# A change to a kernel

A Trainium2 kernel in raw Bass. Each change is traced through the code before it is run; then its result is given, and at the end why.

## The inputs

From the reference program:

~~~python
D_MODEL = 1024
BATCH = 1
SEQ = 256
DEPTH = 2
GRID_W = 64
HEAD_DIM = 64
NA_HEADS = (D_MODEL // 2) // HEAD_DIM
GQA_Q_HEADS = (D_MODEL // 2) // HEAD_DIM
GQA_KV_HEADS = GQA_Q_HEADS // 4
NA_KH_MAX = 8
NA_KW = 16
ROPE_THETA = 10000.0
Q_BLOCK = 128
NA_WIDTH = NA_HEADS * HEAD_DIM
GQA_WIDTH = GQA_Q_HEADS * HEAD_DIM
KV_WIDTH = GQA_KV_HEADS * HEAD_DIM
MIX_WIDTH = NA_WIDTH + GQA_WIDTH
IN_SPLITS = [NA_WIDTH, NA_WIDTH, NA_WIDTH, GQA_WIDTH, KV_WIDTH, KV_WIDTH]
IN_WIDTH = sum(IN_SPLITS)
IN_SPLIT_POINTS = [int(p) for p in np.cumsum(IN_SPLITS)[:-1]]
MEM_LEN = 256
MEM_HEADS = 4
MEM_HEAD_DIM = 128
MEM_WIDTH = MEM_HEADS * MEM_HEAD_DIM
D_FF = ((8 * D_MODEL // 3 + 127) // 128) * 128
CONV_W = 3
EPS = 1e-6
NEG_INF = -1e30
SSD_HEADS = 16
SSD_HEAD_DIM = 64
SSD_WIDTH = SSD_HEADS * SSD_HEAD_DIM
SSD_GROUPS = 4
SSD_STATE = 128
CONV_K = 4
SSD_CHUNK = 128
CONV_DIM = SSD_WIDTH + 2 * SSD_GROUPS * SSD_STATE
ATT_HEADS = 16
ATT_HEAD_DIM = 64
BAND_BLOCK = 128
def setup_inputs(seed=0):
    out = dict(first_inputs(seed))
    for name, value in second_inputs(seed + 1).items():
        if name != "x":
            out[name + "_2"] = value
    return out
def setup_inputs(seed=0):
    import zlib
    import numpy as np
    out = dict(_drawn_inputs(seed))
    spreads = {}
    factors = {'norm_mix': 4.271,
     'gqa_q_norm': 8.0,
     'gqa_k_norm': 8.0,
     'norm_mem_q': 8.0,
     'norm_mem_kv': 7.56,
     'ffn1_norm_2': 4.058,
     'd_skip_2': 37.256,
     'ssd_norm_2': 12.816,
     'q_norm_2': 22.08,
     'k_norm_2': 77.141,
     'ffn2_norm_2': 5.913,
     'conv_b_2': 3.253,
     'dt_bias_2': 2.711,
     'a_log_2': 3.3}
    for name, (base, spread) in spreads.items():
        noise = np.random.default_rng([zlib.crc32(name.encode()), seed]).standard_normal(out[name].shape)
        drawn = base * np.exp(spread * noise) if base else spread * noise
        out[name] = __import__('jax').numpy.asarray(drawn.astype(out[name].dtype))
    for name, factor in factors.items():
        out[name] = (out[name] * factor).astype(out[name].dtype)
    return out
~~~

## The kernel

This version passes the check below. Parts that the changes do not touch are left out, as marked.

~~~python
from contextlib import ExitStack
import numpy as np
import concourse.bass as bass
from concourse import mybir
F32 = mybir.dt.float32
FR = mybir.dt.float32r
I32 = mybir.dt.int32
ALU = mybir.AluOpType
ACT = mybir.ActivationFunctionType
AX = mybir.AxisListType
DEPTH = 2
S = 256
# ... lines 13 to 37 left out
    def then_inc(self, sig, *keys):
        sig.n += sig.step
        for k in keys:
            sig.at[k] = sig.n
        if self.ins is not None:
            self.ins.then_inc(sig.sem, sig.step)
# ... lines 44 to 47 left out
    def wait_ge(self, sig, key=None):
        if self.eng is None:
            return
        v = sig.n if key is None else sig.at[key]
        if v > self.reached.get(sig.name, 0):
            self.reached[sig.name] = v
            self.eng.wait_ge(sig.sem, v)
# ... lines 55 to 68 left out
    def tt(self, o, a, b, op):
        return Issued(self.eng and self.eng.tensor_tensor(o, a, b, op))
# ... lines 71 to 90 left out
class Steps:
    def __init__(self, gen, rate=0.0):
        self.gen, self.rate, self.owed = gen, rate, 0.0
    def beat(self, rate=None):
        self.owed += self.rate if rate is None else rate
        while self.owed >= 0.999:
            self.owed -= 1
            next(self.gen, None)
    def rest(self):
        for _ in self.gen:
            pass
def build(nc, x, xt, mem, memt, wts, wdt, bias, par, cst, gf, out):
    with ExitStack() as ctx:
        def sb(name, shape, dt=F32):
            return ctx.enter_context(nc.sbuf_tensor(name, shape, dt))
        X = sb("X", [128, 2, 1024])
# ... lines 107 to 110 left out
        GX = sb("GX", [128, 2, FF, S], FR)
        GH, GL = GX[:, 0, :, :], GX[:, 1, :, :]
# ... lines 113 to 115 left out
        TMP = sb("TMP", [128, 5144])
        SQ = sb("SQ", [128, 4, 256])
# ... lines 118 to 130 left out
        rows = nc.dram_tensor("rows", (DEPTH, 16 * S), F32, kind="Internal").ap()
# ... lines 132 to 144 left out
        rows_out = signal("rows_out", 16)
        bias_in, dt_in, stored = (signal(n, 16) for n in ("bias_in", "dt_in", "stored"))
        tile, summed, spread, scored, turned, weighed, ssd = (
            signal(n) for n in ("tile", "summed", "spread", "scored", "turned", "weighed", "ssd"))
        hi, ahi, squared, aout, exped, ready = (
            signal(n) for n in ("hi", "ahi", "squared", "aout", "exped", "ready"))
        lo, alo, xnew, dout, small, added, made = (
# ... lines 152 to 159 left out
        BANK, HALF = {}, {}
        SIDES = [(HH, HL, 0), (GH, GL, 14)]
        WHOLE = tuple(range(7))
        WT, SCB, TRB, OB, STB = (0, 1, 2), (3, 4), (5,), (6,), (7,)
# ... lines 164 to 170 left out
        def bank(key):
            return PS[BANK[key]]
# ... lines 173 to 180 left out
        def G(side, m):
            if side and m >= 14:
                return HH[:, m - 14, :], HL[:, m - 14, :]
            return GH[:, m, :], GL[:, m, :]
        def G2(side, m):
            if side and m >= 14:
                a, b = HH[:, m - 14:m - 12, :], HL[:, m - 14:m - 12, :]
# ... lines 188 to 202 stand in the diff
        def rot_q(t):
            return TMP[:, 3584 + t * 512:4096 + t * 512]
        def rot_k(t):
            return TMP[:, 4608 + t * 128:4736 + t * 128]
        def rot_tmp(t):
            return TMP[:, 4864 + t * 128:4992 + t * 128]
        def rot_sq(t):
            return SQ.rearrange("p k s -> p (k s)")[:, t * 512:t * 512 + 512]
        def band_t(i):
            return TMP[:, 3584 + i % 6 * 256:3840 + i % 6 * 256]
        def sq_t(i):
            return TMP[:, i % 4 * 256:i % 4 * 256 + 256]
        def dec_t(h):
            return TMP[:, 1024 + h % 4 * 512:1536 + h % 4 * 512]
# ... lines 217 to 225 left out
        def sq_wide(t):
            return TMP[:, t * 512:t * 512 + 512]
        def y_sq(m):
            return sq_t(m)
        def junk(i):
            return TMP[:, 3072 + i % 2 * 512:3584 + i % 2 * 512]
        def gate_t(t):
            return TMP[:, t * 512:t * 512 + 512]
        def pair_t(n):
            o = (1024, 1536, 2048, 2560, 4096, 4608)[n // 2 % 6] + n % 2 * 256
            return TMP[:, o:o + 256]
# ... lines 237 to 240 left out
        NA_RATES = [3, 3, 3] + [1, 1, 0] * 3 + [1, 1, 1]
        NA_PARTS = [3, 3, 3] + [1, 1, 1] + [1, 2, 1] * 2 + [1, 1, 1]
        GQA_RATES = [1, 1, 1] + [1, 1, 0] * 4
# ... lines 244 to 252 stand in the diff
            return j if j < 4 else j + 8 if j < 8 else j - 4
        SSD_RATE = 1.5
        def turn_at(n):
# ... lines 256 to 266 left out
        XG = TMP[:, 0:8]
        XT = TMP[:, 8:2056].rearrange("p (k s) -> p k s", k=KD)
        MEMT = M[:, 8192:10240].rearrange("p (t d) -> p t d", t=2)
        RBM = SQ[:, 1, :]
# ... lines 271 to 331 left out
        def mem_heads(L):
            hs = []
            for h in range(4):
                hs.append(dict(q=[MQ[:, h, t * 128:t * 128 + 128] for t in range(2)], k=[MK[:, h, :]] * 2,
# ... lines 336 to 340 left out
        def dil_heads(L):
            hs = []
            for h in range(16):
                p0, m = 64 * (h % 2), h // 2
                hs.append(dict(q=[Q2[p0:p0 + 64, m, t * 128:t * 128 + 128] for t in range(2)],
                               k=[K2[p0:p0 + 64, m, 0:128], K2[p0:p0 + 64, m, :]],
                               scale=[SCL[:, t, 2 * place(m) + h % 2:2 * place(m) + h % 2 + 1] for t in range(2)],
                               bias=cc(C_LC, 384),
                               v=[V2[:, t, h * 64:h * 64 + 64] for t in range(2)], dst=m,
                               q_by=(aout, ("qkt", L, 0 if m < 4 else 3, m % 4 // 2)),
                               k_by=(aout, ("qkt", L, 1 + m // 4, m % 4 // 2)), v_by=("v2", L, h // 8),
                               scale_by=("scl", L, m // 4)))
            return hs
# ... lines 354 to 359 stand in the diff
            return keys_of(widths, t)
        def probs_of(widths, a):
# ... lines 362 to 364 left out
        def pe_program(e):
            holds, order, at = {}, list(range(8)), [0]
            def take(key, allowed):
                b = next(x for x in order if x in allowed)
                order.remove(b)
                order.append(b)
                old = holds.get(b)
                for by in (aout, dout, alo, xnew, made, joined):
                    if old in by.at:
                        e.wait_ge(by, old)
                holds[b], BANK[key] = key, b
                return PS[b]
            def low_of(key):
                return glo if key[0] == "g" else alo
            def turn_x(st, c, by, allowed=WHOLE):
                for k in (4 * c, 4 * c + 2):
                    ps = take(("xt", st, k // 2), allowed)
                    for i in range(4):
                        t, f = i % 2, k + i // 2
                        e.wait_ge(*by(c, t))
                        src = X[:, t, f * 128:f * 128 + 128]
# ... lines 386 to 407 left out
            def fm_four(keys, acts, st, by, allowed=WHOLE, over=None):
                ps = []
                HALF[keys[0], 0] = at[0] // 8
                for part in range(2):
                    for n in range(4):
# ... lines 413 to 419 left out
                        if opening:
                            piece, h = PARTS[at[0] // 4], at[0] // 8
                            for i in range(4 * part, 4 * part + 4):
                                ah, al, made_by = acts[i]
                                o = (at[0] + i - 4 * part) % 8 * 128
                                e.wait_ge(ahi, made_by)
                                e.wait_ge(hi, piece)
                                e.mm(ps[n], WH[:, h % HS, o:o + 128], ah, i == 0, False)
                                e.wait_ge(alo, made_by)
# ... lines 429 to 446 left out
            def fm_tile(key, acts, allowed=WHOLE):
                ps = take(key, allowed)[:, 0:S]
                for i, (ah, al, made_by) in enumerate(acts):
                    h, o = at[0] // 8, at[0] % 8 * 128
                    e.wait_ge(lo, h)
                    e.wait_ge(low_of(made_by), made_by)
                    wh, wl = WH[:, h % HS, o:o + 128], WL[:, h % HS, o:o + 128]
                    last = i == len(acts) - 1
                    e.mm(ps, wh, ah, i == 0, False)
                    e.mm(ps, wh, al, False, False)
                    m = e.mm(ps, wl, ah, False, last)
                    at[0] += 1
                    done = [key] if last else []
                    if at[0] % 8 == 0:
                        done.append(("half", h))
                    if done:
                        m.then_inc(tile, *done)
                HALF[key] = h
# ... lines 465 to 545 left out
            def residual(name, acts, st=None, allowed=WHOLE, late=None, first=None):
                for c in range(2):
                    for i, _ in enumerate(tm_wide((name, c), acts, 512, allowed if c or first is None else first)):
                        if c == 1 and st is not None and i == turn_at(len(acts)):
                            turn_x(st, 0, lambda c, t: (xnew, (name, c, t)), allowed)
                        if c == 0 and late is not None and i in late:
# ... lines 552 to 555 left out
                    pass
            def attention(a, heads, widths, fill, rates, two=True, prep=None):
                n, rate = len(heads) // 2, iter(rates)
# ... lines 559 to 565 stand in the diff
                        for u in range(2):
                            h = heads[2 * i + u]
                            m = e.mm(ps[u][:, keys_of(widths, t)], h["q"][t], h["k"][t], True, True)
                            if t == 1:
                                m.then_inc(scored, (a, 2 * i + u))
                def turn_probs(j):
                    ps = take((a, "t", j), SCB[0:1] if a[0] == "mem" and j == 3 else TRB)
                    e.wait_ge(scaled, (a, "p", j))
                    if widths[0] == 256:
                        blocks = [(0, 0), (128, 256), (256, 128), (384, 384)]
                    elif widths[0] == 160:
                        blocks = [(0, 0), (128, 256), (160, 128), (288, 384)]
                    else:
                        blocks = [(0, 0), (128, 128), (256, 256)]
                    for d, s in blocks:
# ... lines 581 to 587 stand in the diff
                        os = [take((a, "o", 2 * i + u), (6 + u,) if i == 0 else (4 + u,))[:, 0:256] for u in range(2)]
                    for j in (2 * i, 2 * i + 1):
                        e.wait_ge(aout, heads[j]["v_by"])
                        e.wait_ge(aout, (a, "t", j))
                    banded = widths[0] == 160
                    for u in range(2):
                        w = 160 if banded else 256
                        e.mm(os[u][:, 0:w], heads[2 * i + u]["v"][0], prob_t(a, 2 * i + u)[:, 0:w], True, False)
                    for u in range(2):
                        v = heads[2 * i + u]["v"][1]
                        if banded:
                            e.mm(os[u][:, 160:256], v, prob_t(a, 2 * i + u)[:, 224:320], False, False)
                            m = e.mm(os[u][:, 96:160], v, prob_t(a, 2 * i + u)[:, 160:224], False, True)
                        elif widths[0] == 256:
                            m = e.mm(os[u], v, prob_t(a, 2 * i + u)[:, 256:512], False, True)
# ... lines 603 to 608 stand in the diff
                    if i == 0:
                        yield
                    for u in range(2):
# ... lines 612 to 619 stand in the diff
                        for k in range(n):
                            weigh(k)
                    fill.beat(next(rate))
            def occupy(n):
                for _ in range(n):
                    e.mm(PS[7][:, 0:256], SQ[:, 0, 0:128], SQ[:, 0, :], True, True)
            def block1(L):
# ... lines 627 to 635 left out
                fm_tile(("nk", L, 0), mix)
# ... lines 637 to 686 left out
                def crossed(name, acts, st):
                    ps = [None, None]
                    for c, i in CROSSED:
# ... lines 690 to 694 left out
                        e.wait_ge(alo, made_by)
# ... lines 696 to 730 left out
                ffn, whole = acts_of(("ffn", L), 0), acts_of(("wffn", L), 1)
# ... lines 732 to 752 left out
            def block2(L):
# ... lines 754 to 758 left out
                mix, whole = acts_of(("mix2", L), side), acts_of(("wmix2", L), 1 - side)
# ... lines 760 to 801 left out
                wide_steps = (s for b, banks in ((2, (0, 1)), (3, (6, 7)))
                              for s in tm_wide(("qk", L, b), mix, 512, banks))
                for n in range(16):
                    fm_tile(("xbc", L, n), whole, (2, 3, 4, 5))
                    next(wide_steps)
# ... lines 807 to 813 left out
                        for q in range(2):
                            turn_qk(1, q, (0, 1))
# ... lines 816 to 828 stand in the diff
                                m = e.turn(ps[:, t * 256 + q * 128:t * 256 + q * 128 + 128],
                                           XC[:, 2 * b + q, t * 128:t * 128 + 128], ident)
# ... lines 831 to 837 stand in the diff
                            ssd, ("cb", L, g))
                        yield
                fill = Steps(others())
                dilated = attention(("dil", L), dil_heads(L), [128, 256], fill, DIL_RATES, prep=Steps(prepared()))
                for i, _ in enumerate(tm_wide(("v2", L, 0), mix, 512, (0, 1))):
                    if i == 5:
                        next(dilated)
                    if 1 <= i < 7:
                        turn_qk((0, 2, 3)[(i - 1) // 2], (i - 1) % 2,
                                (BANK["xbc", L, 11 + i] if i <= 2 else 7 - (i - 1) % 2,))
                run(dilated)
                def y_sums(g):
                    if g % 2 == 0:
                        take(("ys", L, g // 2), (3, 6))
# ... lines 852 to 864 left out
                def y_pair(p):
                    ob = take(("y", L, p), (3, 6))
                    e.wait_ge(dout, ("xd", L, 3))
                    os = [ob[64 * u:64 * u + 64, 0:256] for u in range(2)]
# ... lines 869 to 875 left out
                    m.then_inc(weighed, ("y", L, p))
# ... lines 877 to 902 left out
        def act_program(e):
# ... lines 904 to 914 left out
            def high_x(st, k, gain, side):
                e.wait_ge(turned, ("xt", st, k // 2))
                dst, src = H(side, k), bank(("xt", st, k // 2))[:, k % 2 * 256:k % 2 * 256 + 256]
                if st[0] == "mix":
                    dst, src = grid_columns(dst), grid_rows(src)
                e.act(ACT.Copy, dst, src, scale=gain).then_inc(ahi, (st, k))
# ... lines 921 to 954 left out
            def copies_x(st):
                for q in range(4):
                    e.wait_ge(alo, (st, 2 * q + 1))
                    e.act(ACT.Copy, xs_pair(q), bank(("xt", st, q))[:, :]).then_inc(aout, ("xt", st, q))
            def high_whole(st, k, gain, side):
                e.wait_ge(wider if st[0] == "wffn" else widened, (st, k // 2))
                e.act(ACT.Copy, H(side, k), xs_t(k), scale=gain).then_inc(ahi, (st, k))
# ... lines 962 to 981 left out
            def attention(a, heads, widths, fill, rates, two=True, prep=None):
                n, rate = len(heads) // 2, iter(rates)
                def exps(j):
                    h = heads[j]
                    biased = h["bias"] is not None
                    nm, den = smc(520 + 4 * (j % 4), 2), smc(522 + 4 * (j % 4), 2)
                    if j >= 4:
                        e.wait_ge(turned, (a, j - 4))
                    if fused(a, j):
# ... lines 991 to 997 stand in the diff
                        sl = keys_of(widths, t)
                        m = e.act(ACT.Exp, exp_t(a, j)[:, exps_of(widths, t)], src[:, sl], scale=-1.0 if fused(a, j) else 1.0 if biased else h["scale"][t],
                                  bias=nm[:, t:t + 1], acc=den[:, t:t + 1])
                        if t == 0:
                            m.then_inc(exped, (a, j, 0))
                    if biased:
                        m.then_inc(exped, (a, j))
# ... lines 1005 to 1011 stand in the diff
                    if widths[0] == 160:
                        dst = dst[:, 0:320].rearrange("p (b n) -> p b n", b=2)
                    else:
                        dst = dst[:, 0:sum(widths)]
                    e.act(ACT.Copy, dst, src).then_inc(aout, (a, "t", j))
                def high(i):
# ... lines 1018 to 1024 stand in the diff
                            e.act(ACT.Copy, GH[:, d, :], o).then_inc(ahi, (a, d))
                        return
# ... lines 1027 to 1035 stand in the diff
                        probs(2 * i - 1)
                    if i < n:
                        exps(2 * i)
                    if i >= 1 and short and not both:
                        probs(2 * i - 1)
                    if i < n:
                        exps(2 * i + 1)
                    if i == 0:
                        yield
                    fill.beat(next(rate))
                    if i >= 1 and not short and not both:
                        probs(2 * i - 1)
                    fill.beat(next(rate))
                    fill.beat(next(rate))
                    if i >= 1 and two:
                        high(i - 1)
                if not two:
                    for i in range(n):
                        high(i)
            def block1(L):
                side = 1 if L else 0
                pb = L * P1
                if L == 0:
                    def high_in(k):
                        e.wait_ge(xt_in[k // 4], 0)
                        e.act(ACT.Copy, H(0, k), XT[:, k, :], scale=XG[:, k:k + 1]).then_inc(ahi, (("mix", 0), k))
# ... lines 1062 to 1232 left out
                def high(p):
                    e.wait_ge(made, ("gv", L, p))
                    e.act(ACT.Copy, G(1, p)[0], conv_c(2 * p + 1)).then_inc(ahi, ("g", L, p))
# ... lines 1236 to 1258 left out
            def swiglu(f, L, side, gain, then=(), final=False):
                def rest(n):
                    key = (f, L, "t", n)
                    e.wait_ge(tile, key)
                    if n >= 12:
                        e.wait_ge(alo, (f, L, "g", n // 2 - 6))
# ... lines 1265 to 1268 left out
                def high(p):
                    e.wait_ge(made, (f, L, "h", p))
                    e.act(ACT.Copy, G(side, p)[0], pair_t(2 * p + 1)).then_inc(ahi, (f, L, "g", p))
# ... lines 1272 to 1289 left out
            def block2(L):
# ... lines 1291 to 1353 left out
                for n in range(16):
# ... lines 1355 to 1359 left out
                    if n == 2:
                        e.wait_ge(ssd, ("dt", L))
                        e.act(ACT.Copy, SQ[0:32, 3, :], bank(("dt", L))[0:32, 0:S]).then_inc(aout, ("dt", L))
# ... lines 1363 to 1366 left out
                    if n == 10:
                        e.wait_ge(ssd, ("cumt", L))
                        e.act(ACT.Copy, SQ[0:16, 2, :], bank(("cumt", L))[0:16, 0:256]).then_inc(aout, ("cumt", L))
# ... lines 1370 to 1378 left out
                def others():
# ... lines 1380 to 1386 left out
                            z_tanh(m - 1)
                        yield
# ... lines 1389 to 1395 stand in the diff
                        last_raw_out()
                    if i % 2 == 0 and i < 6:
# ... lines 1398 to 1400 left out
                    if i == 6:
                        next(dilated)
                values_out(("v2", L, 0), V2, 0, ("rx", ("mix2", L)))
                run(dilated)
                def decay(h):
# ... lines 1406 to 1409 left out
                    e.act(ACT.Exp, pair, pair).then_inc(exped, ("dec", L, h))
# ... lines 1411 to 1415 left out
                def yk_high(m):
                    e.wait_ge(made, ("yn", L, m))
                    e.act(ACT.Copy, GH[:, 8 + m, :], yn_t(m)).then_inc(ahi, ("yk", L, m))
# ... lines 1419 to 1453 left out
        def dve_program(e):
            def lows(key):
                lows_to(min(HALF[key] + AHEAD, 2 * UNITS - 1))
            def lows_to(n):
                while e.half <= n:
                    h = e.half
                    e.wait_ge(hi, h)
                    e.tt(WL[:, h % HS, :], RAW[:, h % RAWS, :],
                         WH[:, h % HS, :].bitcast(F32), ALU.subtract).then_inc(lo, h)
                    e.half += 1
            def low_x(st, k, gain, side):
                e.wait_ge(ahi, (st, k | 1))
                dst, src, high = Lw(side, k), bank(("xt", st, k // 2))[:, k % 2 * 256:k % 2 * 256 + 256], H(side, k)
                if st[0] == "mix":
                    dst, src, high = grid_columns(dst), grid_rows(src), grid_columns(high)
                i = e.stt(dst, src, gain, high.bitcast(F32), ALU.mult, ALU.subtract)
                if k % 2 == 0:
                    i.then_inc(alo, (st, k))
                else:
                    i.then_inc(alo, (st, k), ("xt", st, k // 2))
            def low_whole(st, k, gain, side):
                e.wait_ge(ahi, (st, k))
                e.stt(Lw(side, k), xs_t(k), gain, H(side, k).bitcast(F32), ALU.mult, ALU.subtract).then_inc(alo, (st, k))
# ... lines 1477 to 1552 left out
            def residual(name, n, st=None, gain=None, side=0, gained=False, scaled=False, late=None, behind=False, hold=False):
# ... lines 1554 to 1565 left out
                for c in range(2):
                    for i in range(n):
# ... lines 1568 to 1570 left out
                        if c == 1 and i == turn_at(n) and st is not None:
                            for k in range(4):
                                low_x(st, k, gain(k), side)
                        if c == 0 and late is not None and i in late:
# ... lines 1575 to 1580 left out
                    pass
            def attention(a, heads, widths, fill, rates, two=True, prep=None, after=None):
                n, tot, rate = len(heads) // 2, sum(widths), iter(rates)
                def low(i):
                    for j in ((2 * i + 1,) if two else (2 * i, 2 * i + 1)):
                        d, o = heads[j]["dst"], (a, "o", i if two else j)
                        e.wait_ge(ahi, (a, d))
                        if a[0] in ("na", "gqa"):
# ... lines 1589 to 1596 stand in the diff
                    ab = bank((a, "s", j))
                    if not fused(a, j):
# ... lines 1599 to 1607 stand in the diff
                            e.wait_ge(bias_in, a[1])
                        if fused(a, j):
                            for t in range(2):
                                sl = keys_of(widths, t)
                                m = e.least(src[:, sl], ab[:, sl], h["bias"][:, sl], -1.0, nm[:, t:t + 1])
                            m.then_inc(dout, (a, "s", j))
                            return
                        for t in range(2):
                            sl = keys_of(widths, t)
                            m = e.stt(src[:, sl], ab[:, sl], h["scale"][t], h["bias"][:, sl], ALU.mult, ALU.add)
                        m.then_inc(dout, (a, "s", j))
                        e.wait_ge(dout)
                    else:
                        src = ab
                    if widths[0] == widths[1]:
                        e.peak(nm, src[:, 0:tot].rearrange("p (t k) -> p t k", t=2)).then_inc(small, (a, "max", j))
                    else:
                        for t in range(2):
                            e.peak(nm[:, t:t + 1], src[:, keys_of(widths, t)]).then_inc(small, (a, "max", j))
                    if h["bias"] is None:
                        e.wait_ge(small)
                        for t in range(2):
                            e.tt(nm[:, t:t + 1], nm[:, t:t + 1], h["scale"][t], ALU.mult).then_inc(
                                small, (a, "max", j))
                def inverse(j):
                    den = smc(522 + 4 * (j % 4), 2)
                    if heads[j]["bias"] is not None:
                        e.wait_ge(exped, (a, j))
# ... lines 1636 to 1641 stand in the diff
                        maxima(2 * i + 1)
                    if i == 0:
                        yield
                    behind = a[0] == "gqa"
                    if behind and i >= 1:
                        for _ in range(3):
                            fill.beat(next(rate))
                    if i < n:
                        inverse(2 * i)
                    if a == ("na", 0) and i == 0:
                        lows_to(e.half)
                    if i >= 2 and two:
                        low(i - 2)
                    if i < n:
                        inverse(2 * i + 1)
                    if after is not None and i in after:
                        after[i]()
# ... lines 1659 to 1666 stand in the diff
            def block1(L):
                side = 1 if L else 0
                pb = L * P1
                def gain(k):
                    return col(pb + P_MIX + k)
                if L == 0:
                    def low_in(k):
                        e.wait_ge(ahi, (("mix", 0), k))
                        e.stt(Lw(0, k), XT[:, k, :], XG[:, k:k + 1], H(0, k).bitcast(F32), ALU.mult, ALU.subtract).then_inc(
                            alo, (("mix", 0), k))
                    for k in range(4):
                        low_in(k)
                    for h in range(2):
                        for u in range(2):
                            o, piece = u * 512, PARTS[2 * h + u]
                            e.wait_ge(hi, piece)
                            e.tt(WL[:, h, o:o + 512], RAW[:, h, o:o + 512], WH[:, h, o:o + 512].bitcast(F32),
                                 ALU.subtract).then_inc(lo, piece)
# ... lines 1685 to 1766 left out
                def memory(k):
                    e.wait_ge(ahi, (("mkv", L), k))
                    e.stt(Lw(1 - side, k), MEMX[:, k, :], col(pb + P_MKV + k), H(1 - side, k).bitcast(F32),
                          ALU.mult, ALU.subtract).then_inc(alo, (("mkv", L), k))
# ... lines 1771 to 1930 left out
            def swiglu(f, L, side, gain, then=(), final=False):
# ... lines 1932 to 1939 left out
                def low(p):
                    gh, gl = G(side, p)
                    e.wait_ge(ahi, (f, L, "g", p))
                    e.tt(gl, pair_t(2 * p + 1), gh.bitcast(F32), ALU.subtract).then_inc(alo, (f, L, "g", p))
# ... lines 1944 to 1973 left out
            def block2(L):
# ... lines 1975 to 1987 left out
                e.tt(WDL, WD.rearrange("p (k n) -> p k n", k=KD), WDH.bitcast(F32), ALU.subtract).then_inc(
# ... lines 1989 to 2085 left out
                def z_end(m):
                    key = ("z", L, m)
                    e.wait_ge(scored, (("dil", L), 2 * m + 1))
                    e.wait_ge(ready, ("zt", L, m))
                    e.stt(Z[:, m, :], band_t(m), 1.0, bank(key)[:, 0:S], ALU.add, ALU.mult).then_inc(dout, key)
                def others():
                    for i in range(KD):
                        lows((("v2", L, 1), i))
# ... lines 2094 to 2102 stand in the diff
                    yield from residual(("wa", L), 8, behind=True, hold=True)
                def prepared():
                    for b in range(4):
                        key = ("xd", L, b)
                        e.wait_ge(ssd, key)
                        ps = bank(key)
                        for t in range(2):
                            dst = XD[:, t, b * 256:b * 256 + 256].rearrange("p (h d) -> p h d", h=4)
                            by = DT[:, t * 16 + 4 * b:t * 16 + 4 * b + 4].unsqueeze(2).to_broadcast([128, 4, 64])
                            m = e.tt(dst, ps[:, t * 256:t * 256 + 256].rearrange("p (h d) -> p h d", h=4), by, ALU.mult)
                        m.then_inc(dout, key)
                        yield
                    for g in range(4):
                        key = ("cb", L, g)
                        e.wait_ge(ssd, key)
# ... lines 2118 to 2124 stand in the diff
                        behind(16 + i // 2)
                    if i == 3:
                        sums(3)
                        last_scales(L)
                    if i == 6:
                        next(dilated)
                run(dilated)
                def decay(h):
                    ab, tb = cum_t(L, h), dec_t(h)
                    if h >= 4:
                        e.wait_ge(weighed, ("y", L, h // 2 - 2))
# ... lines 2136 to 2139 left out
                def masked(h):
                    tb, g = dec_t(h), h // 4
                    e.wait_ge(exped, ("dec", L, h))
                    e.wait_ge(dout, ("cb", L, g))
                    e.tt(tb[:, 0:384], tb[:, 0:384], CB[:, g * 384:g * 384 + 384], ALU.mult).then_inc(
                        made, ("mask", L, h))
                def y_skip(m):
                    y = XC[:, m, :]
                    e.wait_ge(weighed, ("y", L, m))
# ... lines 2149 to 2158 left out
                def y_normed(g):
                    key = ("ry", L, g)
                    e.wait_ge(spread, key)
                    for m in (2 * g, 2 * g + 1):
                        if m >= 6:
                            e.wait_ge(alo, ("yk", L, m - 6))
# ... lines 2165 to 2169 left out
                def yk_low(m):
                    e.wait_ge(ahi, ("yk", L, m))
                    e.tt(GL[:, 8 + m, :], yn_t(m), GH[:, 8 + m, :].bitcast(F32), ALU.subtract).then_inc(
# ... lines 2173 to 2239 left out
            e.fill(SQ[:, 0, :], 0.0).then_inc(made, "zeros")
# ... lines 2241 to 2247 left out
        def pool_program(e):
# ... lines 2249 to 2277 left out
            e.wait_ge(alo, (("mix", 0), KD - 1))
            clear(0)
            for L in range(DEPTH):
# ... lines 2281 to 2300 left out
                e.wait_ge(weighed, (("mem", L), 1))
# ... lines 2302 to 2308 left out
                for p in range(FF):
                    gh, gl = G(1, p)
                    e.wait_ge(ahi, ("g", L, p))
                    e.tt(gl, conv_t(2 * p + 1)[:, 260:516], gh.bitcast(F32), ALU.subtract).then_inc(glo, ("g", L, p))
# ... lines 2313 to 2346 left out
        def sp_program(e):
# ... lines 2348 to 2351 left out
            e.dma(TMP[:, 0:1032], xt[:, 0:1032]).then_inc(xt_in[0], 0)
# ... lines 2353 to 2355 left out
            e.dma(TMP[:, 1032:2056], xt[:, 1032:2056]).then_inc(xt_in[1], 0)
# ... lines 2357 to 2360 left out
            for h in range(RAWS, 2 * UNITS):
# ... lines 2362 to 2373 left out
                if h == HALVES1 - 20:
                    e.wait_ge(weighed, (("mem", 0), 1))
                    e.dma(BIAS, bias[1, :, :, :]).then_inc(bias_in, 1)
                if h == 2 * HALVES1 - 20:
                    e.wait_ge(weighed, (("mem", 1), 1))
                    e.dma(GF, gf).then_inc(bias_in, 2)
                for L in range(DEPTH):
# ... lines 2381 to 2384 left out
                    if h == 2 * HALVES1 + L * HALVES2 + 99:
                        e.wait_ge(aout, ("cumt", L))
                        e.dma(rows[L:L + 1, :].rearrange("o (h s) -> (o h) s", h=16), SQ[0:16, 2, :]).then_inc(rows_out, L)
                    for q in range(4):
                        if h == 2 * HALVES1 + L * HALVES2 + 114 + q:
                            e.wait_ge(rows_out, L)
                            e.wait_ge(tile, (("v2", L, 1), 1))
                            dst = CUMS[0 if L else 1][q // 2][:, 4 * (q % 2):4 * (q % 2) + 4, :]
                            src = rows[L:L + 1, 4 * q * S:4 * (q + 1) * S].to_broadcast([128, 4 * S])
                            e.dma(dst.rearrange("p h s -> p (h s)"), src).then_inc(cum_in[q], L)
# ... lines 2395 to 2511 left out
    for dil in (4, 16):
# ... lines 2513 to 2554 left out
~~~

## The check

Each version is built for the chip and then run in the instruction-level simulator with its race detector on. The run must end, and the outputs must be finite and agree with the reference within bounds. A version can fail by a data race, a semaphore race, a deadlock, NaN or inf, wrong values, a read of memory that it has not written, or a refusal by the build. The simulator fills memory that was never written with NaN and refuses most reads of bytes that still belong to an earlier tile.

## Change 1, to the kernel above

~~~diff
--- before.py
+++ after.py
@@ -188,15 +188,21 @@
             else:
                 a, b = GH[:, m:m + 2, :], GL[:, m:m + 2, :]
             return a.rearrange("p k s -> p (k s)"), b.rearrange("p k s -> p (k s)")
-        def src_t(i):
+        def src_t(a, i):
+            if a[0] == "dil":
+                return TMP[:, i % 3 * 384:i % 3 * 384 + 384]
             return TMP[:, i % 2 * 512:i % 2 * 512 + 512]
         def exp_t(a, i):
             if a[0] == "dil":
-                return TMP[:, 1024 + i % 4 * 384:1408 + i % 4 * 384]
+                return TMP[:, 1152 + i % 4 * 384:1536 + i % 4 * 384]
             if i % 4 == 3:
                 return M[:, 11776:12288]
             return TMP[:, 1024 + i % 4 * 512:1536 + i % 4 * 512]
         def prob_t(a, i):
+            if a[0] == "dil":
+                if i % 4 < 2:
+                    return TMP[:, 2688 + i % 4 * 384:3072 + i % 4 * 384]
+                return SQ.rearrange("p k s -> p (k s)")[:, i % 2 * 384:i % 2 * 384 + 384]
             if a[0] != "mem":
                 i = i % 2
             return TMP[:, 2560 + i * 512:3072 + i * 512]
@@ -244,9 +250,8 @@
         PLAIN = [(c, i) for c in range(2) for i in range(4)]
         CROSSED = [(0, 0), (0, 1), (0, 2), (1, 0), (0, 3), (1, 1), (1, 2), (1, 3)]
         MEM_RATES = [1, 1, 1, 2, 3, 0, 0, 0, 0]
-        DIL_RATES = [1, 1, 1] + [1, 1, 0] * 3 + [0, 1, 0] * 5
-        PREP_RATES = [0, 0, 0] + [0, 1, 0] + [1, 1, 0] + [0, 0, 0] + [1, 0, 0] * 5
-        DIL_PARTS = [0, 0, 0] + [2, 2, 1] + [1, 1, 0] * 2 + [0, 1, 0] * 5
+        DIL_RATES = [1, 1, 1, 0, 0] + [1, 1, 1, 1, 0] + [1, 0, 1, 1, 0] * 2 + [0, 1, 0, 1, 0]
+        PREP_RATES = [0, 0, 0, 0, 0] * 2 + [0, 2, 0, 0, 0] * 2 + [2, 0, 2, 0, 0]
         def fused(a, j):
             return a[0] == "dil" and j < 8
         def place(j):
@@ -354,6 +359,9 @@
         def keys_of(widths, t):
             o = widths[0] * t
             return slice(o, o + widths[t])
+        def out_of(a, i):
+            o = i % 2 * 256 if a[0] == "dil" else 0
+            return bank((a, "o", i))[:, o:o + 256]
         def exps_of(widths, t):
             if widths[0] == 160:
                 return slice(352 * t, 352 * t + 160)
@@ -559,7 +567,10 @@
                 def scores(i):
                     ps = []
                     for j in (2 * i, 2 * i + 1):
-                        ps.append(take((a, "s", j), SCB[j % 2:j % 2 + 1]))
+                        banks = SCB
+                        if a[0] == "dil" and j % 4 >= 2:
+                            banks = (5, 6) if j < 4 else (0, 1)
+                        ps.append(take((a, "s", j), banks[j % 2:j % 2 + 1]))
                         e.wait_ge(*heads[j]["q_by"])
                         e.wait_ge(*heads[j]["k_by"])
                     for t in range(2):
@@ -581,7 +592,15 @@
                         m = e.turn(ps[:, d:d + 128], exp_t(a, j)[:, s:s + 128], ident)
                     m.then_inc(turned, (a, j))
                 def weigh(i):
-                    if two:
+                    if a[0] == "dil":
+                        o = i % 2 * 256
+                        if i % 2 == 0:
+                            take((a, "o", i), OB)
+                        else:
+                            BANK[a, "o", i] = BANK[a, "o", i - 1]
+                            holds[BANK[a, "o", i]] = (a, "o", i)
+                        os = [bank((a, "o", i))[64 * u:64 * u + 64, o:o + 256] for u in range(2)]
+                    elif two:
                         ob = take((a, "o", i), OB)
                         os = [ob[64 * u:64 * u + 64, 0:256] for u in range(2)]
                     else:
@@ -603,6 +622,25 @@
                         else:
                             m = e.mm(os[u][:, 128:256], v, prob_t(a, 2 * i + u)[:, 256:384], False, True)
                     m.then_inc(weighed, (a, i))
+                def by_fours():
+                    for k in range(n // 2 + 1):
+                        if k < n // 2:
+                            scores(2 * k)
+                            if k == 0:
+                                yield
+                            scores(2 * k + 1)
+                        for u in range(4):
+                            if k >= 1:
+                                turn_probs(4 * k - 4 + u)
+                            fill.beat(next(rate))
+                            prep.beat(PREP_RATES[5 * k + u])
+                        if k >= 1:
+                            weigh(2 * k - 2)
+                            weigh(2 * k - 1)
+                        fill.beat(next(rate))
+                if a[0] == "dil":
+                    yield from by_fours()
+                    return
                 for i in range(n + 1):
                     if i < n:
                         scores(i)
@@ -612,8 +650,6 @@
                         if i >= 1:
                             turn_probs(2 * i - 2 + u)
                         fill.beat(next(rate))
-                        if prep is not None:
-                            prep.beat(PREP_RATES[3 * i + u])
                     if i >= 1 and two:
                         weigh(i - 1)
                     if i == n and not two:
@@ -816,13 +852,13 @@
                 def others():
                     yield from tm_wide(("v2", L, 1), mix, 512, (2, 7))
                     for m in range(8):
-                        fm_tile(("z", L, m), whole, WT if m >= 2 else (0, 1))
+                        fm_tile(("z", L, m), whole, (2, 7))
                         yield
                     acts = [(GH[:, m, :], GL[:, m, :], (("dil", L), m)) for m in range(8)]
                     yield from residual(("wa", L), acts, allowed=WT + STB)
                 def prepared():
                     for b in range(4):
-                        ps = take(("xd", L, b), (0, 1) if b < 3 else STB)
+                        ps = take(("xd", L, b), (0, 1))
                         for q in range(2):
                             e.wait_ge(ready, ("xc", L, 2 * b + q))
                             for t in range(2):
@@ -831,7 +867,7 @@
                         m.then_inc(ssd, ("xd", L, b))
                         yield
                     for g in range(4):
-                        ps = take(("cb", L, g), STB)
+                        ps = take(("cb", L, g), (0, 1))
                         e.wait_ge(ready, ("xc", L, 12 + g))
                         e.mm(ps[:, 0:256], XC[:, 8 + g, 0:128], XC[:, 12 + g, :], True, True)
                         e.mm(ps[:, 256:384], XC[:, 8 + g, 128:256], XC[:, 12 + g, 128:256], True, True).then_inc(
@@ -991,7 +1027,7 @@
                         e.wait_ge(dout, (a, "s", j))
                     else:
                         e.wait_ge(small, (a, "max", j))
-                    src = src_t(j) if biased else bank((a, "s", j))
+                    src = src_t(a, j) if biased else bank((a, "s", j))
                     if a[0] == "na":
                         e.wait_ge(cleared, a[1])
                     for t in range(2):
@@ -1005,7 +1041,12 @@
                     else:
                         m.then_inc(aout, (a, "s", j), (a, "e", j))
                 def probs(j):
-                    if j >= 2 and two:
+                    if a[0] == "dil":
+                        if j == 3:
+                            e.wait_ge(rows_out, a[1])
+                        if j >= 4:
+                            e.wait_ge(weighed, (a, j // 2 - 2))
+                    elif j >= 2 and two:
                         e.wait_ge(weighed, (a, j // 2 - 1))
                     e.wait_ge(turned, (a, j))
                     src, dst = probs_of(widths, bank((a, "t", j))), prob_t(a, j)
@@ -1018,7 +1059,7 @@
                     e.wait_ge(weighed, (a, i))
                     if two:
                         d = heads[2 * i]["dst"]
-                        o = bank((a, "o", i))[:, 0:256]
+                        o = out_of(a, i)
                         if a[0] in ("na", "gqa"):
                             e.act(ACT.Copy, grid_rows(GH[:, d, :]), grid_columns(o)).then_inc(ahi, (a, d))
                         else:
@@ -1027,9 +1068,26 @@
                     for j in (2 * i, 2 * i + 1):
                         d = heads[j]["dst"]
                         e.act(ACT.Copy, GH[:, d, :], bank((a, "o", j))[:, 0:256]).then_inc(ahi, (a, d))
+                def by_fours():
+                    for k in range(n // 2 + 1):
+                        for u in range(4):
+                            if k >= 1:
+                                probs(4 * k - 4 + u)
+                            if k < n // 2:
+                                exps(4 * k + u)
+                            if k == 0 and u == 1:
+                                yield
+                            fill.beat(next(rate))
+                        if k >= 1:
+                            high(2 * k - 2)
+                            high(2 * k - 1)
+                        fill.beat(next(rate))
+                if a[0] == "dil":
+                    yield from by_fours()
+                    return
                 short = a[0] == "gqa" or a == ("na", 0)
                 for i in range(n + 1):
-                    both = a[0] == "dil" and i >= 2 or not two and i == n
+                    both = not two and i == n
                     if i >= 1:
                         probs(2 * i - 2)
                     if both:
@@ -1389,7 +1447,7 @@
                     z_tanh(7)
                     yield from residual(("wa", L), 8)
                 fill = Steps(others())
-                dilated = attention(("dil", L), dil_heads(L), [128, 256], fill, DIL_PARTS)
+                dilated = attention(("dil", L), dil_heads(L), [128, 256], fill, DIL_RATES)
                 for i in range(KD):
                     highs((("v2", L, 0), i))
                     if i == 0:
@@ -1589,8 +1647,8 @@
                             e.tt(grid_rows(GL[:, d, :]), grid_columns(bank(o)[:, 0:256]),
                                  grid_rows(GH[:, d, :].bitcast(F32)), ALU.subtract).then_inc(alo, (a, d), o)
                             continue
-                        e.tt(GL[:, d, :], bank(o)[:, 0:256], GH[:, d, :].bitcast(F32), ALU.subtract).then_inc(
-                            alo, (a, d), o)
+                        src = out_of(a, i) if two else bank(o)[:, 0:256]
+                        e.tt(GL[:, d, :], src, GH[:, d, :].bitcast(F32), ALU.subtract).then_inc(alo, (a, d), o)
                 def maxima(j):
                     h = heads[j]
                     nm = smc(520 + 4 * (j % 4), 2)
@@ -1599,9 +1657,10 @@
                         e.wait_ge(small, h["scale_by"])
                     e.wait_ge(scored, (a, j))
                     if h["bias"] is not None:
-                        src = src_t(j)
-                        if j >= 2:
-                            e.wait_ge(exped, (a, j - 2))
+                        src = src_t(a, j)
+                        back = 3 if a[0] == "dil" else 2
+                        if j >= back:
+                            e.wait_ge(exped, (a, j - back))
                         if a == ("na", 0):
                             e.wait_ge(pair_bias_in[j // 2], 0)
                         elif a[0] == "na":
@@ -1636,6 +1695,28 @@
                     else:
                         e.wait_ge(aout, (a, "e", j))
                     e.recip(den, den).then_inc(small, (a, "den", j))
+                def by_fours():
+                    for k in range(n // 2 + 1):
+                        if k < n // 2:
+                            maxima(4 * k)
+                            maxima(4 * k + 1)
+                        if k == 0:
+                            yield
+                        for u in range(4):
+                            if k < n // 2:
+                                if u < 2:
+                                    maxima(4 * k + 2 + u)
+                                inverse(4 * k + u)
+                            if u < 2 and k >= 2:
+                                low(2 * k - 4 + u)
+                            fill.beat(next(rate))
+                            prep.beat(PREP_RATES[5 * k + u])
+                        fill.beat(next(rate))
+                    low(n - 2)
+                    low(n - 1)
+                if a[0] == "dil":
+                    yield from by_fours()
+                    return
                 for i in range(n + 1):
                     if i < n:
                         maxima(2 * i)
@@ -1659,8 +1740,6 @@
                     if not behind or i == n:
                         for u in range(3):
                             fill.beat(next(rate))
-                            if prep is not None:
-                                prep.beat(PREP_RATES[3 * i + u])
                 if not two:
                     low(n - 2)
                 low(n - 1)
@@ -2094,9 +2173,7 @@
                         yield
                     for m in range(8):
                         lows(("z", L, m))
-                        if 2 <= m < 7:
-                            z_end(m - 2)
-                        if m >= 6:
+                        if m >= 1:
                             z_end(m - 1)
                         yield
                     z_end(7)
@@ -2118,7 +2195,7 @@
                         e.tt(CB[:, g * 384:g * 384 + 384], bank(key)[:, 0:384], cc(C_CA, 384), ALU.mult).then_inc(dout, key)
                         yield
                 fill = Steps(others())
-                dilated = attention(("dil", L), dil_heads(L), [128, 256], fill, DIL_PARTS, prep=Steps(prepared()))
+                dilated = attention(("dil", L), dil_heads(L), [128, 256], fill, DIL_RATES, prep=Steps(prepared()))
                 for i in range(KD):
                     lows((("v2", L, 0), i))
                     if i % 2 == 0:
~~~

### Trace

1. Hunks in order.
- `src_t(a, i)`, dil: three slots, TMP 0-1152. `exp_t`: four slots, 1152-2688. `prob_t`: slots 0,1 at TMP 2688-3456; slots 2,3 at flat SQ 0-384 and 384-768.
- Rates: 25 entries, `DIL_PARTS` removed.
- `out_of`: dil output at column `i % 2 * 256`.
- PE `scores`: banks 3,4; heads with `j % 4 >= 2` use 5,6 (j<4) or 0,1.
- PE `weigh`: even and odd pair share bank 6.
- PE `by_fours`; old `prep.beat` removed.
- z tiles to banks (2,7); xd and cb to (0,1).
- ACT: `probs` waits, `high`, `by_fours`, `DIL_RATES`.
- DVE: `low`, `back = 3`, `by_fours`, `z_end(m - 1)`.

2. Counts. n = 8, k = 0..4, five beats each: 25 rates, largest PREP index 24. DIL_RATES sums to 3+4+3+3+2 = 15, leaving one of the 8+8 steps. The old sum was 3+6+5 = 14, so a rest call outside the printed lines already finishes the fill. PREP_RATES sums to 2+2+4 = 8 = four xd plus four cb. All steps run.

3. TMP. `band_t` starts at 3584, above 3456. `maxima(j)` waits `exped (a, j - 3)`, the reader of the same src slot. `exps(j)` waits `turned (a, j - 4)` for its exp slot. `probs(j)` waits `weighed (a, j // 2 - 2)`: j=4 waits weigh(0), which read slots 0,1; j=15 waits weigh(5), slots 10%4 and 11%4 = 2,3. These reuses are closed. Earlier users of TMP 2560-2688 and 1024-1152 are in lines left out.

4. SQ. Slot 3 (384-768) covers SQ[:, 2, :] (512-768), written by ACT as cumt and read by SP: `e.dma(rows[...], SQ[0:16, 2, :]).then_inc(rows_out, L)`. `probs(3)` waits `rows_out, a[1]`. Slot 2 (0-384) stays clear of it; SQ[0:32, 3, :] starts at 768. That DMA waits only `aout ("cumt", L)`, made at n == 10, before the attention, so no cycle appears in the printed lines. `prob_t` at 2560 was plain F32 TMP, and SQ is F32 too, legal for ACT writes and as a matmul operand (`occupy` reads it). The `rot_sq` and `RBM` users are left out. Later rows: `probs(7)` follows weigh(1), which follows `aout (a, "t", 3)`, hence the wait too.

5. Score banks. k=0: s0→3, s1→4, yield, s2→5, s3→6. `take` waits the old holder's key on `dout`; `maxima` posts `dout (a, "s", j)` after its read. k=1: s4,s5→3,4 wait s0,s1; s6,s7→0,1, whose holder is ("v2", L, 0), released on `aout` by `values_out` before ACT's `run(dilated)`. turn_probs(0) takes bank 5 after `dout` s2; weigh(0) takes 6 after s3. For j ≥ 8, `dout` comes after the `stt`, and `peak` and `exps` read src in TMP, so the bank is free then. Before the yield, banks 5,6 are untouched by scores.

6. Banks 0,1 with prep. k=2: s10→0, s11→1; u=1 takes xd0, xd1, waiting `dout` s10, s11. DVE makes `maxima(10)` at u=0 and `maxima(11)` at u=1 before its own `prep.beat` at u=1. k=3: s14, s15 wait `dout ("xd", L, 0/1)`, made in DVE's k=2. xd2, xd3 mirror this. k=4 u=0: cb0, cb1 wait xd2, xd3; u=2: cb2, cb3 wait DVE's cb0, cb1 from u=0. No cycle and every reader is released first.

7. Shared output bank 6. k=1: weigh(0) writes columns 0-256, weigh(1) columns 256-512, with no wait between. Each opens with `start=True`. The Trainium skill, PSUM — Partial Sum Buffer, states that such a matmul clears bits over the bank and quadrants, not data. Pair 0's group is finished in PE order, so its values survive. Values are safe.

8. Is bank 6 read while weigh(1) writes it? ACT `high(0)` waits only `e.wait_ge(weighed, (a, i))`, that is weigh(0), then reads `out_of(a, 0)`, all 128 partitions. weigh(1) waits `aout (a, "t", 2)` and `(a, "t", 3)`, made by probs(2), probs(3), both earlier on ACT than `high(0)`. PE issues weigh(1) right after weigh(0). What stands on ACT between probs(3) and high(0) at k=1: `exps(7)` and a fill beat of rate 1. exps(7) waits `dout` s7, from PE scores issued before weigh(0). It does not order against weigh(1).

9. The fill beat. Steps run so far: k=0 gives 3, k=1 gives 4, so step 7 is still a v2 step, `highs(...)` presumably; PE's step 7 is issued at u=3, before weigh(0). Nothing ACT waits on there can come from PE after weigh(1), since DIL_RATES[9] = 0 and PE's next work is k=2. A weight slot wait on `tile` could refer only to PE work issued earlier. At k=4 the beat at u=3 is step 15 (z m=6), whose ACT part is `z_tanh(m - 1)`, again earlier PE work. So `high(2k-2)` has only `weighed (a, 2k-2)`.

10. Does `wait_ge` reach further? `v = sig.at[key]` is the count at weigh(2k-2)'s last matmul; weigh(2k-1) increments one higher, and `reached` holds at most weigh(2k-3) from `high` or `probs`. ACT's read of columns 0-256 of bank 6 is therefore unordered with PE's writes to columns 256-512 in the same quadrants. The same skill page states that two engines on one bank and quadrant collide even at disjoint columns. Timing makes the overlap likely: weigh(0) ends, ACT starts `high(0)` as PE streams four weigh(1) matmuls. This arises at k = 1..4 in both layers.

11. ACT against DVE on bank 6. `low(2k-4)` waits `ahi (a, d)` of the even pair only and reads columns 0-256, while `high(2k-3)` reads 256-512. In k≥2, DVE does `inverse(4k)` first, waiting `exped (a, 4k)`, which ACT makes after both highs of round k-1 were issued. At the end, `inverse` is absent in k=4 and `low(n - 2)` = low(6) waits only high(6), so it can read while high(7) reads the same bank: a second, read-against-read overlap.

12. Release of bank 6. `holds` is set to the odd key; weigh(2) waits `alo (a, "o", 1)`, made by low(1) at k=2 u=1, after low(0), and needing high(1) from ACT's k=1. DVE's `inverse(9)` before it needs exps(9), after probs(5), after PE turn_probs(5), all ahead of weigh(2). No deadlock.

13. z tiles. Banks 2,7 alternate: z(m) waits `dout` z(m-2), made at DVE step m-1, at the same beat positions. `z_end` waits `scored (dil, 2m+1)`: z_end(0) at step 10 (k=2), needs s1; z_end(2) at step 12 (k=3), z_end(5) at step 15, all scored. ACT's `zt` for m-1 comes at the same step. z0 and z1 wait v2 releases on `aout`, whose lines are left out. The printed order shows no cycle.

14. Weighing. SBUF slots, score banks and prep banks close on printed waits, and no deadlock was found. The first fault is step 10: `high(0)` reads bank 6 while weigh(1) writes it, unordered on every schedule; step 11's tail overlap comes later. If the detector tracked only bytes, the disjoint columns would pass. The forecast is a PSUM bank conflict reported as a data race.

Verdict before the run: it fails with a data race (chance of passing: 27 in 100).

### Result

The version failed with a data race.

~~~text
PsumBankConflict: PSUM bank conflict (core 0): Activation READ(PS6) and the earlier PE WRITE(PS6) both use PSUM bank 6, partitions 0-31, and nothing orders them: the earlier instruction is PE instruction #5898 and engine Activation is only synchronized with PE instructions through #5895.
Prior Instruction I-17494 :  PE Matmult out=[dt.float32@PS6_set+384:[[512, 64], [1, 128]]] in=[dt.float32@SQ_set+256:[[1024, 128], [1, 128]], dt.float32@M_set+11392:[[12288, 128], [1, 64]]] start_tensor_calc=False stop_tensor_calc=True tile_size=(128, 64) tile_position=(0, 0) 
Current Instruction I-3561 : ACT Activation wait:S[s_weighed]>=21 out=[dt.float32r@GX_set:[[11264, 128], [1, 256]]] in=[dt.float32@PS6_set:[[512, 128], [1, 256]], 0, 1, 0] func=ActivationFunctionType.Copy  update:S[s_ahi]++1
~~~

## Trying a fix

Step 10 found it: PE #5898 writes PS6+384 from SQ+256, which is `weigh(1)` for head 2. The Activation read at PS6+0 is `high(0)`, synchronized only through #5895. `high` must wait for the odd pair; `low` must likewise wait for its `high`, closing step 11's tail.

~~~diff
--- before.py
+++ after.py
@@ -1057,5 +1057,5 @@
                     e.act(ACT.Copy, dst, src).then_inc(aout, (a, "t", j))
                 def high(i):
-                    e.wait_ge(weighed, (a, i))
+                    e.wait_ge(weighed, (a, i | 1 if a[0] == "dil" else i))
                     if two:
                         d = heads[2 * i]["dst"]
@@ -1643,5 +1643,5 @@
                     for j in ((2 * i + 1,) if two else (2 * i, 2 * i + 1)):
                         d, o = heads[j]["dst"], (a, "o", i if two else j)
-                        e.wait_ge(ahi, (a, d))
+                        e.wait_ge(ahi, (a, d | 1 if a[0] == "dil" else d))
                         if a[0] in ("na", "gqa"):
                             e.tt(grid_rows(GL[:, d, :]), grid_columns(bank(o)[:, 0:256]),
~~~

Both highs now follow both weighs, and both lows follow both highs; the next even weigh already waits for the odd low through `alo`. The odd weigh needs only probs that ACT issued before `high`, so no cycle arises. No space or count changes. The remaining risk is a hidden fault in reused TMP or SQ bytes whose other users are in left-out lines, which keeps the chance moderate. Chance of passing: 73 in 100.

The patched version passed the check.

The pass bears out the wait on both weighs and shows no further fault; the patched version was not run on a chip. The patch cures and gives up the even copy's overlap with the odd weigh and the even `low`'s overlap with the odd copy, both of which one bank forbids. Separate banks would give up the sharing. The wait in `low` was not tested alone. "needs only probs" is false: weigh also does `e.wait_ge(aout, heads[j]["v_by"])`.

## Why change 1 failed

The Trainium skill, PSUM — Partial Sum Buffer, gives the rule: two engines on one bank and quadrant collide even at disjoint columns, reads against reads included. On a chip this raises `PSUM_COLLISION` and readers mostly get wrong data. Before the change each odd pair, too, took the bank through `take`, which waited for the old holder's release on `alo`; the odd branch skips `take`.

The trace in hindsight. The forecast was right, by the real cause: steps 8 to 10 named it. Step 2 miscounts: `PREP_RATES[5 * k + u]` with k up to 4 and u up to 3 reaches index 23, not 24, which changes nothing. Step 7's "no wait between" is too strong: weigh(1) waits `aout (a, "t", 3)`, as step 8 says, though that does not order it against `high(0)`. Step 11's cover by `inverse(4k)` holds for k = 2 and 3 only: at k = 4, low(4) waits only high(4) and is unordered with high(5), an overlap that the step missed and that `d | 1` also removes. Step 14's doubt, whether the detector tracks only bytes, is settled: it reports by bank and partitions. Step 11's second fault, low(6) against high(7), was not reported, since the run stopped earlier; the patched version removes it with `d | 1`. Steps 2, 3, 4, 5, 9 and 13 rested partly on left-out lines (the rest call, earlier TMP and SQ users, `values_out`, `highs`, v2 releases). The patched version keeps those places, so in the simulator they hold.

To carry over. When a change packs two results into different columns of one PSUM bank, check that every reader is ordered with every matmul into that bank and quadrant, before it or after it, and that ACT and DVE reads of the same bank and quadrant are ordered with each other. A branch that skips the bank allocator also skips its waits.
